# A change to a kernel

A Trainium2 kernel in raw Bass. Each change is traced through the code before it is run; then its result is given, and at the end why.

## The inputs

From the reference program:

~~~python
D_MODEL = 1024
BATCH = 1
SEQ = 256
DEPTH = 2
DEC_BATCH = 1
DEC_SEQ = 64
PAST_LEN = 512
CHUNK = 64
N_A_LAYERS = DEPTH // 2
N_B_LAYERS = DEPTH - N_A_LAYERS
N_DENSE = (DEPTH + 1) // 2
N_MOE = DEPTH // 2
GDN_HEADS = 8
GDN_DK = 128
GDN_DV = 128
GDN_QK_W = GDN_HEADS * GDN_DK
GDN_V_W = GDN_HEADS * GDN_DV
GDN_CONV_DIM = 2 * GDN_QK_W + GDN_V_W
GDN_IN_W = GDN_CONV_DIM + GDN_V_W + 2 * GDN_HEADS
CONV_W = 4
FOX_HEADS = 16
FOX_HEAD_DIM = D_MODEL // FOX_HEADS
FOX_W = FOX_HEADS * FOX_HEAD_DIM
KV_PROJ_W = 2 * FOX_W + FOX_HEADS
Q_BLOCK = 128
D_FF = 2816
N_EXPERTS = 8
TOP_K = 2
D_FF_EXPERT = 2816
NORM_EPS = 1e-6
kernel_name = "yoco_gdn_fox_stream_step"
~~~

The reference program's inputs, by name, type and shape:

~~~text
x_prompt: float32 [1, 256, 1024]
x_sample: float32 [1, 64, 1024]
c_prompt: float32 [1, 1024]
c_sample: float32 [1, 1024]
cache_k: float32 [1, 512, 16, 64]
cache_v: float32 [1, 512, 16, 64]
cache_logf: float32 [1, 512, 16]
state_delta: float32 [1, 1, 8, 128, 128]
state_conv: float32 [1, 1, 3, 3072]
ada_w: float32 [2, 1024, 6144]
ada_b: float32 [2, 6144]
pre_mix_g: float32 [2, 1024]
post_mix_g: float32 [2, 1024]
pre_ffn_g: float32 [2, 1024]
post_ffn_g: float32 [2, 1024]
gdn_w_in: float32 [1, 1024, 4112]
gdn_conv_w: float32 [1, 4, 3072]
gdn_a_log: float32 [1, 8]
gdn_dt_bias: float32 [1, 8]
gdn_o_gain: float32 [1, 128]
gdn_w_out: float32 [1, 1024, 1024]
kv_norm_g: float32 [1024]
kv_ada_w: float32 [1024, 2048]
kv_ada_b: float32 [2048]
kv_w: float32 [1024, 2064]
kv_b_f: float32 [16]
fox_w_q: float32 [1, 1024, 1024]
fox_w_o: float32 [1, 1024, 1024]
ffn_w_gate: float32 [1, 1024, 2816]
ffn_w_up: float32 [1, 1024, 2816]
ffn_w_down: float32 [1, 2816, 1024]
moe_router_w: float32 [1, 1024, 8]
moe_router_b: float32 [1, 8]
moe_w_gate: float32 [1, 8, 1024, 2816]
moe_w_up: float32 [1, 8, 1024, 2816]
moe_w_down: float32 [1, 8, 2816, 1024]
~~~

## The kernel

This version passes the check below. Parts that the changes do not touch are left out, as marked.

~~~python
import numpy as np
import concourse.bass as bass
import concourse.mybir as mybir
from concourse.alu_op_type import AluOpType as ALU
from contextlib import ExitStack
F32 = mybir.dt.float32
F32R = mybir.dt.float32r
I32 = mybir.dt.int32
U32 = mybir.dt.uint32
ACT = mybir.ActivationFunctionType
AX = mybir.AxisListType
P = 128
D = 1024
KT = D // P
TP, TS = 256, 64
T = TP + TS
STREAMS = ((0, TP), (TP, TS))
TOKEN_TILES = ((0, 128), (128, 128), (256, 64))
# ... lines 19 to 24 left out
FH, FD = 16, 64
# ... lines 26 to 31 left out
SPL = 3
# ... lines 33 to 43 left out
    def __init__(self, sem):
        self.sem, self.n = sem, 0
    def take(self, count):
        before = self.n
        self.n += count
        return before
class Serial:
    def __init__(self, sem):
        self.sem, self.n = sem, 0
# ... lines 53 to 86 left out
        _, name, k0, kts, c0, n = UP[j]
# ... lines 88 to 126 left out
    before = {first["ffn_up"]: ADA_EARLY, first["kv_w"]: ADA_EARLY + 1}
# ... lines 128 to 137 left out
class Kernel:
    def __init__(self, nc, ctx, i, o):
# ... lines 140 to 147 left out
        sb = self.sb
        self.raw = sb("raw", [P, RAW, SLAB])
        self.x_flat, self.y_flat = sb("xT", [P, 3 * D]), sb("yT", [P, 3 * D])
        self.xT, self.yT = (t[:, 0:KT * T].rearrange("p (k n) -> p k n", k=KT) for t in (self.x_flat, self.y_flat))
        self.x_tok, self.y_tok = (t[:].rearrange("p (t n) -> p t n", t=3) for t in (self.x_flat, self.y_flat))
        self.ident = sb("ident", [P, P])
        self.eps = sb("eps", [P, 1])
        self.ones = sb("ones", [P, P])
        self.tri_incl = sb("tri_incl", [P, P])
        self.tri_strict = sb("tri_strict", [P, P])
# ... lines 158 to 164 stand in the diff
        self.ps = [ctx.enter_context(nc.psum_tensor(f"bank{b}", [P, 512], F32)) for b in range(8)]
        self.raw_full = [self.sem(f"raw_full{s}") for s in range(RAW)]
        self.raw_split = self.sem("raw_split")
        self.hi_ready = self.sem("hi_ready")
        self.split_read = self.sem("split_read")
        self.ada_full = [self.sem(f"ada_full{s}") for s in range(2 * SPL)]
# ... lines 171 to 175 left out
        self.sig = {n: Signal(self.sem(f"mix_{n}")) for n in ("scaled", "added", "squared", "summed", "part", "logs", "root", "coef",
                                                              "times", "by_act", "by_dve", "hi", "lo", "crossed", "grown", "old", "turned", "copied")}
        self.half_copied, self.half_turned = self.sig["copied"].sem, self.sig["turned"].sem
        self.sig["copied"].take(1), self.sig["turned"].take(1)
        self.rstd = self.x_flat[:, KT * T:KT * T + T]
# ... lines 181 to 187 stand in the diff
        self.late_in = self.sem("late_in")
        self.emptied, self.emptied_count = self.sem("emptied"), 0
        self.GAINS = {"pre_mix": 0, "post_mix": 16, "pre_ffn": 32, "post_ffn": 48, "kv": 64}
    def sb(self, name, shape, dt=F32):
        return self.ctx.enter_context(self.nc.sbuf_tensor(name, shape, dt))
    def sem(self, name):
        return self.ctx.enter_context(self.nc.semaphore(name))
    def split_buffers(self, stack, name):
        self.w_hi, self.w_lo = (stack.enter_context(self.nc.sbuf_tensor(f"{part}_{name}", [P, SPL, SLAB], F32R, side="right", align_bytes=128))
# ... lines 197 to 200 left out
    def slab_view(self, t, slot, words, cols, kts, width):
        return t[:, slot, 0:kts * width].rearrange("p (k n) -> p k n", k=kts)[:, :, words:words + cols]
# ... lines 203 to 209 left out
    def load_next(self, sp):
        p = self.loaded
        if p >= RAW:
            kind, n = self.ring[p - RAW]
            sp.wait_ge(self.raw_split if kind == "w" else self.ada_read, n + 1)
# ... lines 215 to 218 left out
        else:
            for words, cols, kts, src in self.slabs[n]:
                width = sum(part[1] for part in self.slabs[n])
                sp.dma_start(self.slab_view(self.raw, p % RAW, words, cols, kts, width), src).then_inc(full, 16)
# ... lines 223 to 242 left out
    def split_lo(self, dve, n):
# ... lines 244 to 246 left out
        w_hi, w_lo = self.halves_of(n)
# ... lines 248 to 277 left out
        for _ in range(min(count, self.ada_total - self.ada_done[eng])):
# ... lines 279 to 316 left out
    def first_pe(self, pe, n):
        part, j = divmod(n, ADA_GROUP // 2)
        block, half = FIRST_BLOCKS[n // 2], n % 2
        bank = (self.ps[0], self.ps[7])[part]
# ... lines 321 to 325 left out
    def first_turn(self, pe, part):
        pe.wait_ge((self.half_copied, self.ada_copied)[part], 1)
        bank = (self.ps[0], self.ps[6])[part]
# ... lines 329 to 334 left out
    def first_dve(self, dve, part):
        dve.wait_ge((self.half_turned, self.ada_turned)[part], 1)
        bank, blocks = (self.ps[0], self.ps[6])[part], slice(part, 4, 2)
# ... lines 338 to 341 left out
    def three(self, pe, out, w_hi, w_lo, x_hi, x_lo, start, stop):
        pe.matmul(out, w_hi, x_hi, start=start, stop=False)
        pe.matmul(out, w_hi, x_lo, start=False, stop=False)
        return pe.matmul(out, w_lo, x_hi, start=False, stop=stop)
    def store(self, eng, q, dst, src):
        eng.dma_start(dst, src).then_inc(self.stores[q], 16)
        self.n_store[q] += 16
    def x_normed(self, kt, s):
        return self.ps[1 + kt // 2][:, kt % 2 * TP:kt % 2 * TP + TP] if s == 0 else self.ps[5][:, kt * TS:(kt + 1) * TS]
    def gain(self, name, layer=0):
        c = self.GAINS[name] + KT * layer
        return self.vec_b[:, c:c + KT]
    def mod_tiles(self, layer, which):
        c = which * KT + (layer * (N_ADA + 2 * KT))
        return self.mod[:, c:c + KT, :]
SH_M, SC_M, GT_M, SH_F, SC_F, GT_F = range(6)
KV_MOD = N_ADA
def setup_phase(k):
    nc, i = k.nc, k.i
    x_tok = k.y_tok
    with nc.sbuf_tensor("row_squares", [P, D], F32) as row_squares, \
# ... lines 363 to 366 left out
            nc.sbuf_tensor("x_squares", [P, 3], F32) as ss, nc.sbuf_tensor("x_diag", [P, 3, P], F32) as diag, \
            nc.semaphore("rows_in") as rows_in, nc.semaphore("first_in") as first_in, nc.semaphore("x_root") as root, nc.semaphore("x_diag_ready") as diag_ready, \
            nc.semaphore("small_in") as small_in, nc.semaphore("const_ready") as const_ready, \
            nc.semaphore("turned") as turned, nc.semaphore("copied") as copied, \
            nc.semaphore("c_cleared") as cleared, nc.semaphore("c_ready") as cond_ready, nc.Block() as block:
# ... lines 372 to 379 left out
        def other(dst, src):
            late.append((dst, src))
# ... lines 382 to 391 left out
        rows(rows_a[48:64], i["kv_ada_b"].rearrange("(r c) -> r c", c=P))
        rows(rows_a[64:112], i["ada_b"][1].rearrange("(r c) -> r c", c=P))
# ... lines 394 to 400 stand in the diff
        for dst, name in ((k.a_log, "gdn_a_log"), (k.dt_bias, "gdn_dt_bias")):
            for c in range(2):
                other(dst[:, H * c:H * c + H], i[name][0].partition_broadcast(P))
            for part in range(2):
                other(dst[TS * part:TS * part + TS, 2 * H:GC], i[name][0, 4 * part:4 * part + 4].partition_broadcast(TS))
        turns = [([rows_b[:]], 89, k.vec_b[:].unsqueeze(1), 89)]
        for t, (t0, nt) in enumerate(TOKEN_TILES):
# ... lines 408 to 415 left out
        def _(sp):
            for n in range(ADA_GROUP // 2):
                k.ada_load(sp, n)
            k.load_through(sp, ADA_GROUP // 2)
# ... lines 420 to 446 left out
        def _(pe):
            def turn(n):
                ins, width, _, _ = turns[n]
                if n >= 2:
                    pe.wait_ge(copied, n - 1)
                for q, src in enumerate(ins):
                    last = pe.transpose(k.ps[6 + n % 2][:, q * width:(q + 1) * width], src, k.ident[0:src.shape[0], 0:src.shape[0]])
                last.then_inc(turned, 1)
# ... lines 455 to 475 left out
        def _(act):
# ... lines 477 to 495 left out
            run(act.activation(ss[:], ss[:], ACT.Ln, scale=1.0 / D, bias=k.eps[:]))
            act.activation(ss[:], ss[:], ACT.Exp, scale=-0.5).then_inc(root, 1)
            k.first_act(act, 0)
            k.ahead_hi(act, 0)
# ... lines 500 to 505 stand in the diff
            for rs in (slice(0, TS), slice(TS, P)):
# ... lines 507 to 513 stand in the diff
                src = k.ps[6 + n % 2][:, 0:len(ins) * width].rearrange("p (q n) -> p q n", n=inner)
                dve.tensor_copy(dst, src).then_inc(copied, 1)
            for n in range(n_first):
# ... lines 517 to 523 left out
            dve.wait_ge(copied, len(turns))
# ... lines 525 to 529 left out
class Renewal:
    def __init__(self, k, gain, scale, shift, halves=True, residual=True, router=False):
        self.k, self.gain, self.scale, self.shift, self.hi, self.lo = k, gain, scale, shift, None, None
# ... lines 533 to 535 left out
        take = {n: s.take for n, s in k.sig.items()}
# ... lines 537 to 550 left out
        sig = self.k.sig
# ... lines 552 to 558 left out
        k, sig = self.k, self.k.sig
# ... lines 560 to 565 left out
        k, sig = self.k, self.k.sig
# ... lines 567 to 599 left out
        for kt in range(self.n_act):
# ... lines 601 to 606 left out
        for kt in range(self.n_act, KT):
            self.scale_dve(dve, kt)
    def act(self, act):
        k, sig = self.k, self.k.sig
# ... lines 611 to 621 left out
        for kt in range(1, KT):
# ... lines 623 to 628 left out
        k, sig = self.k, self.k.sig
# ... lines 630 to 649 left out
        for kt in range(self.n_act, KT):
            self.scale_dve(dve, kt)
        for kt in range(4, KT):
# ... lines 653 to 665 left out
    def __init__(self, k, src, hi, lo):
        self.k, self.src, self.hi, self.lo = k, src, hi, lo
        self.hi0, self.lo0 = k.sig["hi"].take(KT), k.sig["lo"].take(KT)
# ... lines 669 to 673 left out
        for kt in range(KT):
            act.activation(self.hi[:, kt, :], self.src[:, kt, :], ACT.Copy).then_inc(self.k.sig["hi"].sem, 1)
    def dve(self, dve):
        for kt in range(KT):
            dve.wait_ge(self.k.sig["hi"].sem, self.hi0 + kt + 1)
            dve.tensor_tensor(self.lo[:, kt, :], self.src[:, kt, :], self.hi[:, kt, :], ALU.subtract).then_inc(self.k.sig["lo"].sem, 1)
def mixed_phase(k, n0, n_slabs, n_k, x_hi, x_lo, gate, gain, sums, renewal, row_out=None, modulation=False):
    nc, sig = k.nc, k.sig
    groups = n_slabs // len(n_k)
    emptied, emptied0 = k.emptied, k.emptied_count
    k.emptied_count += 2 * KT
    take = {n: sig[n].take for n in sig}
# ... lines 686 to 694 left out
        grown = (sums[:, 4, 0:T], sums[:, 5, 0:T])
# ... lines 696 to 713 left out
            def bank_free(tile):
                if tile >= 6:
                    pe.wait_ge(emptied, emptied0 + 2 * (tile - 5))
            def old_sums():
                pe.wait_ge(sig["old"].sem, old0 + 2 * KT - 1)
# ... lines 719 to 727 left out
            def aside(s, step):
                if s == n_slabs - 1 and step == n_k[-1]:
                    old_sums()
                begin_modulation(s, step)
            dense_tiles(k, pe, n0, n_slabs, n_k, x_hi, x_lo, k.ps[0:6], bank_free, half_done=sig["part"].sem, aside=aside)
            modulate(1)
            pe.wait_ge(sig["summed"].sem, summed0 + KT - 2)
            pe.matmul(sum_bank, k.ones[:], y_sum, start=True, stop=False)
            pe.wait_ge(sig["squared"].sem, squared0 + KT)
            pe.matmul(sum_bank, k.ones[:], k.squares[:, (KT - 1) % 2, :], start=False, stop=True).then_inc(sig["part"].sem, 1)
            modulate(1)
            pe.wait_ge(sig["crossed"].sem, crossed0 + KT)
            pe.matmul(cross_bank, k.ones[:], cross_sum, start=True, stop=True)
            pe.wait_ge(sig["grown"].sem, grown0 + KT - 1)
            pe.matmul(grown_bank, k.ones[:], grown_sum, start=True, stop=True).then_inc(sig["part"].sem, 1)
# ... lines 743 to 748 left out
                    act.wait_ge(sig["part"].sem, part0 + 1)
# ... lines 750 to 752 left out
                    act.wait_ge(sig["summed"].sem, summed0 + t - 2)
                if t == 0:
                    act.wait_ge(sig["old"].sem, old0 + 2 * KT - 1)
                act.activation(y_sum if t == 0 else k.squares[:, t % 2, :], bank[:, 0:T], ACT.Square).then_inc(sig["squared"].sem, 1)
# ... lines 757 to 760 left out
                    act.wait_ge(sig["grown"].sem, grown0 + t - 2)
# ... lines 762 to 768 left out
                act.activation(k.yT[:, kt, :] if kt else old_sum, k.xT[:, kt, :], ACT.Square).then_inc(sig["old"].sem, 1)
# ... lines 770 to 778 left out
            act.wait_ge(sig["part"].sem, part0 + 2)
            run(act.activation(r_y, sum_bank, ACT.Ln, scale=1.0 / D, bias=k.eps[:]))
            act.activation(r_y, r_y, ACT.Exp, scale=-0.5).then_inc(sig["root"].sem, 1)
            act.wait_ge(sig["crossed"].sem, crossed0 + KT + 1)
# ... lines 783 to 789 left out
                    dve.wait_ge(sig["squared"].sem, squared0 + t + 1)
                    if t >= 2:
                        dve.wait_ge(sig["summed"].sem, summed0 + t - 1)
                    dve.tensor_tensor(y_sum, y_sum, k.squares[:, t % 2, :], ALU.add).then_inc(sig["summed"].sem, 1)
                dve.wait_ge(emptied, emptied0 + 2 * t + 1)
                if t == 0:
                    dve.tensor_tensor(cross_sum, k.yT[:, t, :], k.xT[:, t, :], ALU.mult).then_inc(sig["crossed"].sem, 1)
                else:
                    dve.wait_ge(sig["crossed"].sem, crossed0 + t)
                    run(dve.tensor_tensor(cross, k.yT[:, t, :], k.xT[:, t, :], ALU.mult))
                    dve.tensor_tensor(cross_sum, cross_sum, cross, ALU.add).then_inc(sig["crossed"].sem, 1)
# ... lines 801 to 803 left out
                        dve.wait_ge(sig["grown"].sem, grown0 + t - 1)
                    dve.tensor_tensor(grown_sum, grown_sum, grown[t % 2], ALU.add).then_inc(sig["grown"].sem, 1)
# ... lines 806 to 819 left out
                        dve.wait_ge(sig["old"].sem, old0 + KT + kt - 1)
                        dve.tensor_tensor(old_sum, old_sum, k.yT[:, kt, :], ALU.add).then_inc(sig["old"].sem, 1)
# ... lines 822 to 825 left out
            dve.wait_ge(sig["part"].sem, part0 + 3)
# ... lines 827 to 830 left out
            dve.tensor_scalar(cross, cross, 0.0, None, ALU.max).then_inc(sig["crossed"].sem, 1)
            run(add_grown(k, dve, slice(0, 2)))
def dense_tiles(k, pe, n0, n_slabs, n_k, x_hi, x_lo, banks, bank_free, x_ready=None, aside=None, half_done=None):
# ... lines 834 to 837 left out
        w_hi, w_lo = (k.half_view(half, 256, n_k[g]) for half in k.halves_of(m))
# ... lines 839 to 872 left out
    nc, n0, n_slabs = k.nc, k.first["w_in"], 16
# ... lines 874 to 881 left out
            nc.semaphore("rows_kept") as rows_kept, nc.sbuf_tensor("gate_a", [P, 2, GC], F32) as ta, \
# ... lines 883 to 888 left out
        def _(sp):
            for n in range(n0 + 3, n0 + n_slabs):
                if n == n0 + RAW + 1:
                    for dst, src in k.late:
                        sp.dma_start(dst, src).then_inc(k.late_in, 16)
                k.load_through(sp, k.at(n))
        @block.tensor
        def _(pe):
            def bank_free(tile):
                if tile - 6 >= QKV_T:
                    pe.wait_ge(z_ready, tile - 5 - QKV_T)
                elif tile >= 6:
                    pe.wait_ge(xp_ready, tile - 5)
# ... lines 902 to 991 left out
                                      k.gain("pre_mix")[:, tiles].unsqueeze(2).to_broadcast([P, KT // 2, 2]), ALU.mult))
# ... lines 993 to 1027 left out
        def _(pool):
            for t in range(QKV_T):
                if t >= 4:
                    pool.wait_ge(conv_done, t - 3)
                pool.memset(xp[:, t % 4, 0:3], 0.0)
                pool.tensor_copy(xp[:, t % 4, TP + 3:TP + 6], k.conv_cols[:, t, 4:7]).then_inc(xp_ctx, 1)
                pool.wait_ge(xp_ready, t + 1)
                pool.tensor_copy(last_rows[:, t, 0:3], xp[:, t % 4, TP:TP + 3])
                pool.tensor_copy(last_rows[:, t, 3:6], xp[:, t % 4, T + 3:T + 6]).then_inc(rows_kept, 1)
# ... lines 1037 to 1039 left out
    sig = k.sig
    squared, squared0 = sig["squared"].sem, sig["squared"].take(pieces)
    summed, summed0 = sig["summed"].sem, sig["summed"].take(pieces)
# ... lines 1043 to 1047 left out
        def _(sp):
            for n in range(ADA_GROUP, ADA_GROUP + 2 * SPL):
                k.ada_load(sp, n)
        @block.scalar
        def _(act):
            act.preload_act_table_set(LOG_EXP)
            for j in range(pieces):
                act.wait_ge(summed, summed0 + j + 1)
                act.activation(inv[:, j, :], k.ps[1 + j % 4][:], ACT.Ln, bias=k.eps[:]).then_inc(logs, 1)
            for j in range(pieces):
                act.wait_ge(logs, logs0 + j + 1)
                act.activation(inv[:, j, :], inv[:, j, :], ACT.Exp, scale=-0.5).then_inc(root, 1)
            k.ada_act(act, 5)
        @block.tensor
        def _(pe):
            for j in range(pieces):
                pe.wait_ge(squared, squared0 + j + 1)
                if j >= 4:
                    pe.wait_ge(logs, logs0 + j - 3)
                pe.matmul(k.ps[1 + j % 4][:], k.ones[:], sq[:, j % 4, :], start=True, stop=True).then_inc(summed, 1)
            k.ada_pe(pe, 5)
# ... lines 1069 to 1081 left out
def delta_phase(k, qkv, lnb, g, oT, z_silu, hi, lo, last_rows):
# ... lines 1083 to 1088 left out
    with ExitStack() as mem:
        def sb(name, shape):
            return mem.enter_context(nc.sbuf_tensor(name, shape, F32))
# ... lines 1092 to 1105 left out
        gc_sum, nb_ready, gcol_exp, ug_ready, rows_done = (sem(n) for n in (
            "gc_sum", "nb_ready", "gcol_exp", "ug_ready", "rows_done"))
# ... lines 1108 to 1117 left out
        sig = k.sig
        squared, squared0 = sig["squared"].sem, sig["squared"].take(5)
        gated, gated0 = sig["added"].sem, sig["added"].take(5)
        summed, summed0 = sig["summed"].sem, sig["summed"].take(5)
# ... lines 1122 to 1127 left out
        block = mem.enter_context(nc.Block())
        b = k.ps
        U = (0, 1, 2)
        S = 2
# ... lines 1132 to 1157 left out
        def by64(bank, nh=H):
# ... lines 1159 to 1222 left out
            def turn(u, src, banks):
                for h in range(H):
                    if u < S:
                        last = pe.transpose(by128(banks[h // 4])[:, h % 4, :], src[:, h, :], k.ident[:])
                    else:
                        rs, j = part_of(h)
                        last = pe.matmul(by128(banks[0])[rs, j, :], src[:, h, :], k.ident[:], start=True, stop=True)
                return last
# ... lines 1231 to 1564 left out
        def _(act):
# ... lines 1566 to 1646 left out
            def high(n):
                act.wait_ge(scaled, scaled0 + n + 1)
                act.activation(piece(hi, n), piece(oT, n), ACT.Copy).then_inc(hi_done, 1)
# ... lines 1650 to 1669 left out
def copy_phase(k, n0, n_slabs, n_k, x_hi, x_lo, dst, scale=1.0, renewal=None, rows=None, caches=None, modulation=False):
    nc = k.nc
    groups = n_slabs // len(n_k)
    emptied, emptied0 = k.emptied, k.emptied_count
    k.emptied_count += 2 * groups
    with nc.Block() as block:
        @block.sync
        def _(sp):
            if caches is not None:
# ... lines 1679 to 1685 stand in the diff
        @block.tensor
        def _(pe):
# ... lines 1688 to 1693 stand in the diff
                        None if renewal is None else (lambda kt: renewal.high_ready(pe, kt), lambda kt: renewal.ready(pe, kt)),
                        aside=modulated(k, pe) if modulation else rows.turns(pe) if rows is not None else None)
        @block.scalar
        def _(act):
            def finish(group):
                act.wait_ge(k.split_read, n0 + (group + 1) * len(n_k))
                for t in (2 * group, 2 * group + 1):
                    act.activation(dst[:, t, :], k.ps[t % 6][:, 0:T], ACT.Copy, scale=scale).then_inc(emptied, 1)
# ... lines 1702 to 1707 stand in the diff
                k.ahead_hi(act, n0 + s + AHEAD)
                if s == 0 and modulation:
                    k.ada_act(act, ADA_GROUP + 1)
            finish(groups - 1)
        @block.gpsimd
        def _(pool):
            if caches is not None:
                renewal.ready(pool, KT - 1)
                caches.pool(pool)
# ... lines 1717 to 1730 left out
def ffn_up_phase(k, h_hi, h_lo, a_hi, a_lo, renewal):
    nc, n0, n_slabs = k.nc, k.first["ffn_up"], FT
    with nc.sbuf_tensor("gate_silu", [P, 2, T], F32) as gs, \
            nc.semaphore("gate_ready") as gate_ready, nc.semaphore("a_ready") as a_ready, \
            nc.semaphore("a_hi_ready") as hi_ready, nc.semaphore("a_lo_ready") as lo_ready, nc.Block() as block:
        a32 = (k.rstd, k.y_flat[:, KT * T:KT * T + T])
        @block.sync
        def _(sp):
            k.load_through(sp, k.at(n0 + n_slabs - 1) + RAW)
        @block.tensor
        def _(pe):
            def bank_free(tile):
                if tile >= 6:
                    pe.wait_ge(a_ready, (tile - 6) // 2 + 1)
            k.ada_pe(pe, 1)
            dense_tiles(k, pe, n0, n_slabs, [KT], h_hi, h_lo, k.ps[0:6], bank_free,
                        (lambda kt: renewal.high_ready(pe, kt), lambda kt: renewal.ready(pe, kt)), aside=modulated(k, pe))
        @block.scalar
        def _(act):
# ... lines 1750 to 1754 left out
            def high(f):
                act.wait_ge(a_ready, f + 1)
                act.activation(a_hi[:, f, :], a32[f % 2], ACT.Copy).then_inc(hi_ready, 1)
# ... lines 1758 to 1770 left out
        def _(dve):
# ... lines 1772 to 1782 left out
            for s in range(n_slabs):
# ... lines 1784 to 1787 left out
                    k.ada_dve(dve, ADA_GROUP + 1)
                if s >= 1:
# ... lines 1790 to 1807 stand in the diff
        def turn_bank(n):
            return k.ps[7 - n % 2]
        @block.sync
        def _(sp):
            k.load_through(sp, k.at(n0 + n_slabs - 1) + RAW)
            sp.wait_ge(ready, 1)
            k.store(sp, 0, k.o["logf"][0][0].rearrange("(t p) h -> p t h", p=P), logf[:, 0:2, :])
            k.store(sp, 0, k.o["logf"][1][0], logf[0:TS, 2, :])
            sp.wait_ge(sums_kept, 1)
            sp.dma_start(neg_far, neg_rows[0:FH, TP:TP + PAST]).then_inc(caches_in, 16)
        @block.tensor
        def _(pe):
# ... lines 1820 to 1826 left out
            def sums(n):
                if n == 0:
                    pe.wait_ge(ready, 1)
                    pe.wait_ge(copied, copied0 + 4)
                if n < 2:
                    rows(own_sums[:, n * P:(n + 1) * P], prompt_wide, n)
                elif n < 6:
# ... lines 1834 to 1839 stand in the diff
                elif n == 1:
                    pe.wait_ge(pre, 1)
                elif n == 4:
# ... lines 1843 to 1845 left out
                t, half = divmod(n, 2)
                for q in range(4):
# ... lines 1848 to 1898 stand in the diff
            def copy(n):
                t, half = divmod(n, 2)
                dve.wait_ge(turned, turned0 + n + 1)
                dve.tensor_copy(k_past_t[:, 4 * half:4 * half + 4, t * P:(t + 1) * P],
                                turn_bank(n)[:].rearrange("p (q n) -> p q n", q=4)).then_inc(copied, 1)
            run(dve.memset(logf[:], 0.0))
            run(dve.memset(wide, 0.0))
            dve.wait_ge(caches_in, 32)
# ... lines 1907 to 1909 left out
            dve.wait_ge(lf_done, 1)
# ... lines 1911 to 1923 left out
            dve.wait_ge(sums_done, 1)
            dve.tensor_scalar(neg_rows[:, 0:TP], own_sums[:, 0:TP], -1.0, None, ALU.mult)
            dve.tensor_scalar(neg_rows[:, TP + PAST:TP + KEYS_S], own_sums[:, TP:T], -1.0, None, ALU.mult)
            dve.tensor_scalar(neg_rows[:, TP:TP + PAST], past_sums[:, 0:PAST], -1.0, None, ALU.mult).then_inc(sums_kept, 1)
# ... lines 1928 to 1930 left out
KEYS_S = PAST + TS
class FarBias:
    def __init__(self, space, far, first, rest):
        self.space = space.rearrange("p t (h n) -> p (t h) n", n=PAST)
        self.far = far.rearrange("(p two) n -> two p n", two=2)
        self.first, self.rest = first, rest
# ... lines 1937 to 1942 left out
        for part, rs in enumerate((slice(0, FD), slice(FD, P))):
            sp.dma_start(self.space[rs, c0:c0 + p1 - p0, :],
                         self.far[part, p0:p1, :].unsqueeze(0).to_broadcast([FD, p1 - p0, PAST])).then_inc(arrived, 16)
    def ready(self, dve, p):
        if p == 0:
# ... lines 1948 to 1956 stand in the diff
        t, half = divmod(n, 2)
        t0, nt = TOKEN_TILES[t]
        if n >= 2:
            pe.wait_ge(self.copied, self.copied0 + n - 1)
        for q in range(4):
            last = pe.transpose(self.k.ps[6 + n % 2][0:nt, q * P:(q + 1) * P], self.k_new[:, 4 * half + q, t0:t0 + nt], self.k.ident[:])
        last.then_inc(self.turned, 1)
    def dve(self, dve, n):
        t, half = divmod(n, 2)
        nt = TOKEN_TILES[t][1]
        dve.wait_ge(self.turned, self.turned0 + n + 1)
        dve.tensor_copy(self.k_rows[0:nt, t, half * 512:(half + 1) * 512], self.k.ps[6 + n % 2][0:nt, :]).then_inc(self.copied, 1)
# ... lines 1969 to 1974 stand in the diff
    def store(self, sp, name, rows):
        k, o = self.k, self.k.o
        k.store(sp, 0, o[name][0][0].rearrange("(t p) h d -> p t (h d)", p=P), rows[:, 0:2, :])
# ... lines 1978 to 1983 stand in the diff
        self.far_bias.load(sp, 2, FPAIRS, self.far_bias.rest)
FPAIRS = FH // 2
C_NEW = 6 * P
C_PAST = C_NEW + TS
SCORES = C_PAST + PAST
T_PAST, T_NEW = 6 * P, 6 * P + PAST
def attention_phase(k, qT, k_new, k_past, v_new, v_past, caches_in, neg_rows, far_bias, mask, o_hi, o_lo, slots, cleared_in, n_next):
    nc = k.nc
    with ExitStack() as mem:
        def sb(name, shape):
            return mem.enter_context(nc.sbuf_tensor(name, shape, F32))
        def sem(name):
            return mem.enter_context(nc.semaphore(name))
        sc, zero, zeroed = sb("scores", [P, 3, SCORES]), sb("zero_row", [P, D]), sem("zeroed")
# ... lines 1998 to 2000 left out
        turned, turned_copied, mixed = sem("p_turned"), sem("p_copied"), sem("mixed")
# ... lines 2002 to 2012 left out
        def _(sp):
            sp.wait_ge(caches_in, 80)
            sp.dma_start(v_past[:], k.i["cache_v"][0].rearrange("(t p) h d -> p t (h d)", p=P)).then_inc(caches_in, 16)
            sp.wait_ge(far_bias.rest, 32)
            sp.wait_ge(zeroed, 1)
            sp.dma_start(slots.rearrange("(n p) d -> p n d", p=P),
                         zero[:].unsqueeze(1).to_broadcast([P, NE * SLOTS // P, D])).then_inc(cleared_in, 16)
            sp.wait_ge(cleared_in, 48)
        @block.gpsimd
        def _(pool):
            pool.memset(zero[:], 0.0).then_inc(zeroed, 1)
        @block.tensor
        def _(pe):
# ... lines 2026 to 2046 left out
            def turn(p):
                pe.wait_ge(normed, p + 1)
                s = sc[:, p % 3, :]
                for part in range(2):
                    for j in range(3):
                        pe.transpose(b[4 + part][:, j * P:(j + 1) * P], s[:, (3 * part + j) * P:(3 * part + j + 1) * P], k.ident[:])
                for j in range(PAST // P):
                    pe.transpose(b[6][:, j * P:(j + 1) * P], s[:, C_PAST + j * P:C_PAST + (j + 1) * P], k.ident[:])
                pe.transpose(b[5][0:TS, 3 * P:4 * P], s[:, C_NEW:C_PAST], k.ident[:]).then_inc(turned, 1)
# ... lines 2056 to 2100 left out
                def take(out, scores, bias, so_far, lowest):
                    return dve.tensor_tensor_reduce(out, scores, bias, -1.0, so_far, ALU.add, ALU.min, lowest)
# ... lines 2103 to 2182 left out
    def __init__(self, k, past_k, past_logf, mask, v_new, caches_in):
        self.k, self.past_k, self.past_logf, self.mask, self.v_new, self.caches_in = k, past_k, past_logf, mask, v_new, caches_in
# ... lines 2185 to 2202 left out
    def sb(name, shape, dt=F32):
        return mem.enter_context(nc.sbuf_tensor(name, shape, dt))
# ... lines 2205 to 2428 left out
            def turn(r, e, c):
                pe.wait_ge(a_done, silus(r, e, c) + 1)
                if e or c >= 2:
                    pe.wait_ge(a_lo_done, silus(r, e, c) - 1)
                for q in range(CHUNKS[c][1] // P):
                    last = pe.transpose(TB[c % 2][:, q * P:(q + 1) * P], a32[:, c % 2, q * P:(q + 1) * P], k.ident[:])
                last.then_inc(turned, 1)
# ... lines 2436 to 2663 left out
            def keep(r, e):
                dve.wait_ge(k.split_read, r * ROUND_SLABS + (n0 + (e + 1) * EXPERT_SLABS))
                if e >= 2:
                    dve.wait_ge(out_sent[e % 2], sent(r, e))
                dve.tensor_copy(out[:, e % 2, 512:1024], DB[1][:]).then_inc(out_high, 1)
# ... lines 2669 to 2732 left out
    def __init__(self, k, done):
        self.k, self.done = k, done
        self.sums = k.wlf[:, 1, 0:4]
        self.scaled0, self.whole0, self.root0 = (k.sig[n].take(c) for n, c in (("scaled", 3), ("added", 3), ("root", 3)))
        self.told, self.told0 = k.sig["squared"].sem, k.sig["squared"].take(6)
        self.summed, self.summed0 = k.sig["summed"].sem, k.sig["summed"].take(2)
        self.squared, self.squared0 = k.sig["logs"].sem, k.sig["logs"].take(1)
        self.gated, self.gated0 = k.sig["times"].sem, k.sig["times"].take(3)
        self.junk = k.raw[:, 0:2, :].rearrange("p a n -> p (a n)")[:, 0:3 * D].rearrange("p (t n) -> p t n", t=3)
        self.rows = k.raw[:, 2:4, :].rearrange("p a n -> p (a n)")[:, 0:3 * D].rearrange("p (t n) -> p t n", t=3)
# ... lines 2743 to 2797 left out
def build(nc, i, o):
    ctx = ExitStack()
    with ctx:
        k = Kernel(nc, ctx, i, o)
        squares = ctx.enter_context(ExitStack())
        k.squares = squares.enter_context(nc.sbuf_tensor("squares", [P, 3, T], F32))
# ... lines 2804 to 2821 left out
        with ExitStack() as gdn:
            def sb(name, shape, dt=F32):
                return gdn.enter_context(nc.sbuf_tensor(name, shape, dt))
# ... lines 2825 to 2833 left out
            with nc.sbuf_tensor("lnb", [P, GC], F32) as lnb, nc.sbuf_tensor("g", [P, GC], F32) as g:
                with ExitStack() as s:
                    h32 = k.yT
                    h_hi, h_lo = parts(s, "h_mix0")
# ... lines 2838 to 2854 left out
        with ExitStack() as s:
            a_hi, a_lo = parts(s, "ffn_act", FT)
            with ExitStack() as s2:
                h_hi, h_lo = parts(s2, "h_ffn0")
# ... lines 2859 to 2861 left out
            mixed_phase(k, k.first["ffn_down"], 12, [8, 8, 6], a_hi, a_lo, k.mod_tiles(0, GT_F), k.gain("post_ffn", 0),
                        s.enter_context(nc.sbuf_tensor("ffn_sums", [P, 6, T], F32)), to_kv, modulation=True)
        slots = nc.dram_tensor("slot_rows_far", (NE * SLOTS, D), F32).ap()
        with ExitStack() as s:
            def sb(name, shape, dt=F32):
                return s.enter_context(nc.sbuf_tensor(name, shape, dt))
            h_hi, h_lo = parts(s, "h_one")
            cleared_in = s.enter_context(nc.semaphore("cleared_in"))
            k_new, v_new = sb("k_new", [P, KT, T]), sb("v_new", [P, 3, D])
            neg_rows, neg_far = sb("neg_rows", [P, TP + KEYS_S]), nc.dram_tensor("neg_rows_far", (FH, PAST), F32).ap()
# ... lines 2872 to 2887 stand in the diff
            sb("past_place", [P, 2 * SLAB])
            halves = sb("w_early", [P, 2, SLAB], F32R)
            k.placed[n_o] = (halves[:, 0, :], halves[:, 1, :])
            k.split_limit = n_o + 1
            with ExitStack() as s2:
                v_past = s2.enter_context(nc.sbuf_tensor("v_past", [P, PAST // P, D], F32))
# ... lines 2894 to 2898 left out
        with ExitStack() as s:
            def sb(name, shape, dt=F32):
                return s.enter_context(nc.sbuf_tensor(name, shape, dt))
# ... lines 2902 to 2904 left out
            scattered_in, y_in = s.enter_context(nc.semaphore("scattered_in")), [s.enter_context(nc.semaphore(f"y_in{t}")) for t in range(3)]
            k.x_tok, k.y_tok = k.y_tok, k.x_tok
            moe_phase(k, s, to_router, k.yT, h_tok, row, w, idx_f, idx, rounds, slots, scattered_in, y_in,
                         Final(k, s.enter_context(nc.semaphore("y_done"))), s.enter_context(nc.semaphore("gates_ready")))
# ... lines 2909 to 2917 left out
~~~

## The check

Each version is built for the chip and then run in the instruction-level simulator with its race detector on. The run must end, and the outputs must be finite and agree with the reference within bounds. A version can fail by a data race, a semaphore race, a deadlock, NaN or inf, wrong values, a read of memory that it has not written, or a refusal by the build. The simulator fills memory that was never written with NaN and refuses most reads of bytes that still belong to an earlier tile. The race detector takes semaphore waits and drains, with what follows from them, as order. Queue order serves between TensorE's matmuls and transposes, except in the row-tile case below; on another engine it does not order a compute instruction's write after an earlier compute instruction's read, whatever the distance. It also counts as data races, when nothing orders them, two engines on one PSUM bank and 32-partition quadrant, reads included; two matmuls from different row tiles of one tiling mode into one bank and quadrant; and two Pool instructions in which different Q7 cores both read or both write the same 16 partitions, the cores being counted from each operand's start partition. A wait on an engine's compute instruction covers its earlier compute instructions. Most reads of SBUF or PSUM bytes last written under another tensor's name are refused, padding included.

## Change 1, to the kernel above

~~~diff
--- before.py
+++ after.py
@@ -158,7 +158,8 @@
         self.mod = sb("mod", [P, 2 * N_ADA + 2 * KT, 2])
         self.vec_b = sb("vec_b", [P, 89])
         self.coef = sb("coef", [P, KT, 2])
-        self.wlf = sb("wlf", [P, KT, FH])
+        self.wlf_pad = sb("wlf", [P, KT + 1, FH])
+        self.wlf = self.wlf_pad[:, 0:KT, :]
         self.w_router = sb("w_router", [P, KT, NE])
         self.b_router = sb("b_router", [P, NE])
         self.b_forget = sb("b_forget", [P, FH])
@@ -181,7 +182,8 @@
         self.coef_next = sb("coef_next", [P, KT, 2])
         self.router_by_coef = sb("router_by_coef", [P, KT, 2, NE])
         self.vec_a = self.x_flat[:, KT * T + T + 8:KT * T + T + 120]
-        self.ada_sum = self.x_flat[:, KT * T + T + 120:KT * T + T + 128]
+        self.row_sum = self.x_flat[:, KT * T + T + 120:KT * T + T + 136]
+        self.ada_sum = self.row_sum[:, 0:8]
         self.mask = self.y_flat[:, KT * T:KT * T + 2 * P]
         self.stores = [self.sem("stores")]
         self.n_store = [0]
@@ -394,7 +396,7 @@
         rows(conv_rows[:, 0, :], i["gdn_conv_w"][0].rearrange("t (q c) -> (t q) c", c=P))
         rows(conv_rows[0:3 * QKV_T, 1, :], i["state_conv"][0, 0].rearrange("t (q c) -> (t q) c", c=P))
         other(k.wba[:], i["gdn_w_in"][0].rearrange("(k p) n -> p k n", p=P)[:, :, 4 * D:GDN_IN])
-        other(k.wlf[:], i["kv_w"].rearrange("(k p) n -> p k n", p=P)[:, :, 2 * D:2 * D + FH])
+        other(k.wlf, i["kv_w"].rearrange("(k p) n -> p k n", p=P)[:, :, 2 * D:2 * D + FH])
         other(k.w_router[:], i["moe_router_w"][0].rearrange("(k p) n -> p k n", p=P))
         other(k.b_router[:], i["moe_router_b"][0].partition_broadcast(P))
         other(k.b_forget[:], i["kv_b_f"].partition_broadcast(P))
@@ -500,6 +502,7 @@
         @block.vector
         def _(dve):
             dve.memset(ss[:], 1.0)
+            dve.memset(k.wlf_pad[:, KT, :], 0.0)
             dve.memset(k.c_pad[:], 0.0).then_inc(cleared, 1)
             dve.wait_ge(const_ready, 1)
             run = k.dve_chain.on(dve)
@@ -507,7 +510,7 @@
                 last = dve.tensor_copy(k.tri_half[rs, :], k.tri_incl[rs, rs])
             run(last)
             dve.tensor_scalar(k.neg_mask[:], k.tri_half[:], 1.0, -MASKED, ALU.subtract, ALU.mult)
-            dve.tensor_reduce(k.ada_sum[:], k.ident[:].rearrange("p (j c) -> p c j", c=32)[:, 0:8, :], AX.X, ALU.add)
+            dve.tensor_reduce(k.row_sum[:], k.ident[:].rearrange("p (j c) -> p c j", c=32)[:, 0:FH, :], AX.X, ALU.add)
             def copy(n):
                 ins, width, dst, inner = turns[n]
                 dve.wait_ge(turned, n + 1)
@@ -1679,7 +1682,6 @@
                 caches.sp(sp)
             if rows is not None:
                 rows.far_bias.load(sp, 0, 2, rows.far_bias.first)
-                rows.store(sp, "v", rows.v_new)
             k.load_through(sp, k.at(n0 + n_slabs - 1) + RAW)
             if rows is not None:
                 rows.sp(sp)
@@ -1688,6 +1690,8 @@
             def bank_free(tile):
                 if tile >= 6:
                     pe.wait_ge(emptied, emptied0 + tile - 5)
+                if rows is not None:
+                    rows.values.bank_free(pe, tile)
             if modulation:
                 k.ada_pe(pe, 1)
             dense_tiles(k, pe, n0, n_slabs, n_k, x_hi, x_lo, k.ps[0:6], bank_free,
@@ -1702,6 +1706,9 @@
             if renewal is not None:
                 renewal.act(act)
             k.ahead_hi(act, n0 + AHEAD - 1)
+            if rows is not None:
+                rows.values.keep(act, KT - 2)
+                rows.values.keep(act, KT - 1)
             for s in range(n_slabs):
                 if s >= 1 and s % len(n_k) == 0:
                     finish(s // len(n_k) - 1)
@@ -1790,18 +1797,19 @@
                     low(s - 1)
             product(n_slabs - 1)
             low(n_slabs - 1)
-def value_phase(k, h_hi, h_lo, h32, v_new, logf, past_logf, neg_rows, neg_far, past_k, k_past_t, caches_in, query):
+def value_phase(k, h_hi, h_lo, h32, v_new, logf, past_logf, neg_rows, neg_far, past_k, k_past_t, caches_in, query, turns):
     nc, n0, n_slabs = k.nc, k.first["kv_w2"], 4
-    emptied, emptied0 = k.emptied, k.emptied_count
-    k.emptied_count += n_slabs
     with nc.sbuf_tensor("lf_t", [P, 3, FH], F32) as lt, \
             nc.semaphore("lf_done") as lf_done, nc.semaphore("lf_pre") as pre, nc.semaphore("lf_ln") as ln_ready, \
             nc.semaphore("lf_ready") as ready, nc.semaphore("sums_done") as sums_done, nc.semaphore("sums_kept") as sums_kept, \
             nc.Block() as block:
         turned, turned0 = k.sig["turned"].sem, k.sig["turned"].take(8)
         copied, copied0 = k.sig["copied"].sem, k.sig["copied"].take(8)
+        rows_done, rows_done0, rows_kept, rows_kept0 = k.sig["grown"].sem, k.sig["grown"].take(1), k.sig["old"].sem, k.sig["old"].take(1)
         wide = k.squares[:].rearrange("p a n -> p (a n)")[:, 0:7 * P].rearrange("p (t n) -> p t n", n=P)
         logits = k.ps[6][:, 0:3 * FH].rearrange("p (t h) -> p t h", h=FH)
+        lf_rows, forget = k.ps[7][:, 0:T], k.wlf_pad[:].rearrange("p k h -> p (k h)")
+        lf_kept = neg_rows[:, 0:T]
         own_sums, past_sums = k.ps[6][:, 0:T], k.ps[7]
         prompt_wide = [(wide[:, 4, :], P), (wide[:, 5, :], P)]
         sample_wide = [(wide[:, t, :], P) for t in range(PAST // P)] + [(wide[0:TS, 6, :], TS)]
@@ -1834,6 +1842,18 @@
                     rows(past_sums[:, (n - 2) * P:(n - 1) * P], sample_wide, n - 2)
                 elif n == 6:
                     rows(own_sums[:, TP:T], sample_wide, 4).then_inc(sums_done, 1)
+            def forget_rows(part):
+                for q in range(4):
+                    kt = 4 * part + q
+                    last = pe.matmul(lf_rows[32 * q:32 * q + 32, :], forget[:, FH * kt:FH * kt + 32], h32[:, kt, :], start=(part == 0),
+                                     stop=(part == 1))
+                if part:
+                    last.then_inc(rows_done, 1)
+            def forget_logits():
+                pe.wait_ge(rows_kept, rows_kept0 + 1)
+                for t, (t0, nt) in enumerate(TOKEN_TILES):
+                    last = pe.matmul(logits[0:nt, t, :], lf_kept[:, t0:t0 + nt], k.row_sum, start=True, stop=True)
+                last.then_inc(lf_done, 1)
             def turn(n):
                 if n == 0:
                     pe.wait_ge(caches_in, 32)
@@ -1848,51 +1868,53 @@
                     last = pe.transpose(turn_bank(n)[:, q * P:(q + 1) * P], past_k[:, t, (4 * half + q) * P:(4 * half + q + 1) * P],
                                         k.ident[:])
                 last.then_inc(turned, 1)
-            for s in range(n_slabs):
-                m = n0 + s
-                pe.wait_ge(k.raw_split, m + 1)
-                if s >= 2:
-                    pe.wait_ge(emptied, emptied0 + s - 1)
-                w_hi = k.slab_view(k.w_hi, m % SPL, 0, 256, KT, 256)
-                w_lo = k.slab_view(k.w_lo, m % SPL, 0, 256, KT, 256)
-                for t, (t0, nt) in enumerate(TOKEN_TILES):
-                    for kt in range(KT):
-                        x_hi, x_lo = h_hi[:, kt, t0:t0 + nt], h_lo[:, kt, t0:t0 + nt]
-                        last = k.three(pe, k.ps[3 * (s % 2) + t][0:nt, 0:256], x_hi, x_lo, w_hi[:, kt, :], w_lo[:, kt, :],
-                                       start=(kt == 0), stop=(kt == KT - 1))
-                        if t == 2 and kt == KT - 1:
-                            last.then_inc(k.split_read, 1)
-                        step = t * KT + kt
-                        if s == 0:
-                            last = pe.matmul(logits[0:nt, t, :], h32[:, kt, t0:t0 + nt], k.wlf[:, kt, :], start=(kt == 0),
-                                             stop=(kt == KT - 1))
-                            if t == 2 and kt == KT - 1:
-                                last.then_inc(lf_done, 1)
-                        elif s == 2 and step % 3 == 2:
-                            sums(step // 3)
-                        elif s % 2 and step % 6 == 5:
-                            turn(4 * (s // 2) + step // 6)
+            def bank_free(tile):
+                if tile >= 4:
+                    pe.wait_ge(turns.taken, turns.taken0 + tile - 3)
+            def aside(s, step):
+                if s == 0 and step in (1, 3):
+                    forget_rows(step // 2)
+                elif s == 0 and step == KT + 6:
+                    forget_logits()
+                if s >= 1 and step in (5, 9):
+                    turns.pe(pe, 2 * s - 2 + (step == 9))
+                if s == 2 and step % 2 == 0:
+                    sums(step // 2)
+                elif s % 2 and step % 4 == 3:
+                    turn(4 * (s // 2) + step // 4)
+            dense_tiles(k, pe, n0, n_slabs, [KT], h_hi, h_lo, k.ps[0:4], bank_free, aside=aside)
         @block.scalar
         def _(act):
             run = k.act_chain.on(act)
             def finish(s):
                 act.wait_ge(k.split_read, n0 + s + 1)
-                for t, (t0, nt) in enumerate(TOKEN_TILES):
-                    last = act.activation(v_new[0:nt, t, s * 256:(s + 1) * 256], k.ps[3 * (s % 2) + t][0:nt, 0:256], ACT.Copy)
-                last.then_inc(emptied, 1)
+                if s == n_slabs - 1:
+                    act.wait_ge(sums_done, 1)
+                for t in (2 * s, 2 * s + 1):
+                    turns.take(act, t, k.ps[t % 4])
             k.ahead_hi(act, n0 + AHEAD - 1)
             for s in range(n_slabs):
                 if s >= 1:
                     finish(s - 1)
                 k.ahead_hi(act, n0 + s + AHEAD)
+                if s == 0:
+                    act.wait_ge(rows_done, rows_done0 + 1)
+                    act.activation(lf_kept, lf_rows, ACT.Copy).then_inc(rows_kept, 1)
                 if s == 1:
                     act.wait_ge(pre, 1)
                     run(act.activation(lt[:], logf[:], ACT.Abs))
                     run(act.activation(lt[:], lt[:], ACT.Exp, scale=-1.0))
                     act.activation(lt[:], lt[:], ACT.Ln, bias=1.0).then_inc(ln_ready, 1)
+                if s >= 1:
+                    turns.keep(act, 2 * s - 2)
+                    turns.keep(act, 2 * s - 1)
                 if s == 2:
                     query.early_act(act)
             finish(n_slabs - 1)
+        @block.gpsimd
+        def _(pool):
+            pool.wait_ge(turns.turned, turns.turned0 + 2 * n_slabs - 2)
+            pool.memset(v_new[TS:P, 2, 3 * 256:D], 0.0)
         @block.vector
         def _(dve):
             run = k.dve_chain.on(dve)
@@ -1948,9 +1970,40 @@
             dve.wait_ge(self.first, 80)
         elif p == 2:
             dve.wait_ge(self.rest, 32)
+class ValueRows:
+    def __init__(self, k, v_new):
+        self.k, self.v_new = k, v_new
+        (self.taken, self.turned, self.kept), (self.taken0, self.turned0, self.kept0) = zip(
+            *((k.sig[name].sem, k.sig[name].take(KT)) for name in ("squared", "summed", "crossed")))
+        spare = k.squares[:].rearrange("p a n -> p (a n)")
+        self.by_column = [(v_new[:, j % 2, 3 * 256:D], v_new[:, 2, 3 * 256 + P * (j % 2):3 * 256 + P * (j % 2) + TS]) for j in range(KT - 2)]
+        self.by_column += [(spare[:, T * j:T * j + TP], spare[:, T * j + TP:T * j + T]) for j in range(2)]
+    def bank(self, j):
+        return self.k.ps[4 + j % 2]
+    def take(self, act, j, bank):
+        prompt, sample = self.by_column[j]
+        if 2 <= j < KT - 2:
+            act.wait_ge(self.turned, self.turned0 + j - 1)
+        act.activation(prompt, bank[:, 0:TP], ACT.Copy)
+        act.activation(sample, bank[:, TP:T], ACT.Copy).then_inc(self.taken, 1)
+    def pe(self, pe, j):
+        prompt, sample = self.by_column[j]
+        pe.wait_ge(self.taken, self.taken0 + j + 1)
+        if j >= 2:
+            pe.wait_ge(self.kept, self.kept0 + j - 1)
+        for t in range(2):
+            pe.transpose(self.bank(j)[:, t * P:(t + 1) * P], prompt[:, t * P:(t + 1) * P], self.k.ident[:])
+        pe.transpose(self.bank(j)[0:TS, TP:TP + P], sample, self.k.ident[:]).then_inc(self.turned, 1)
+    def keep(self, act, j):
+        act.wait_ge(self.turned, self.turned0 + j + 1)
+        act.activation(self.v_new[:, 0:2, P * j:P * j + P], self.bank(j)[:, 0:TP].rearrange("p (t n) -> p t n", n=P), ACT.Copy)
+        act.activation(self.v_new[0:TS, 2, P * j:P * j + P], self.bank(j)[0:TS, TP:TP + P], ACT.Copy).then_inc(self.kept, 1)
+    def bank_free(self, pe, tile):
+        if 4 <= tile < 6:
+            pe.wait_ge(self.kept, self.kept0 + KT - 5 + tile)
 class KeyRows:
-    def __init__(self, k, k_new, k_rows, v_new, far_bias):
-        self.k, self.k_new, self.k_rows, self.v_new, self.far_bias = k, k_new, k_rows, v_new, far_bias
+    def __init__(self, k, k_new, k_rows, values, far_bias):
+        self.k, self.k_new, self.k_rows, self.values, self.far_bias = k, k_new, k_rows, values, far_bias
         self.turned, self.copied = k.sig["turned"].sem, k.sig["copied"].sem
         self.turned0, self.copied0 = k.sig["turned"].take(6), k.sig["copied"].take(6)
     def pe(self, pe, n):
@@ -1969,6 +2022,8 @@
     def turns(self, pe):
         at = {(0, 2 * KT - 1): (0, 1), (1, 3): (2,), (1, 6): (3,), (1, 12): (4,), (1, 2 * KT - 1): (5,)}
         def after(s, step):
+            if s == 0 and step in (2, 4):
+                self.values.pe(pe, KT - 3 + step // 2)
             for n in at.get((s, step), ()):
                 self.pe(pe, n)
         return after
@@ -1978,6 +2033,8 @@
         k.store(sp, 0, o[name][1][0].rearrange("p h d -> p (h d)"), rows[0:TS, 2, :])
     def sp(self, sp):
         k = self.k
+        sp.wait_ge(self.values.kept, self.values.kept0 + KT)
+        self.store(sp, "v", self.values.v_new)
         sp.wait_ge(self.copied, self.copied0 + 6)
         self.store(sp, "k", self.k_rows)
         sp.wait_ge(k.stores[0], k.n_store[0])
@@ -2872,16 +2929,17 @@
             mask = k.mask
             past_logf, logf = sb("past_logf", [P, PAST // P, FH]), sb("logf", [P, 3, FH])
             caches_in = s.enter_context(nc.semaphore("caches_in"))
+            values = ValueRows(k, v_new)
             past = s.enter_context(ExitStack())
             past_k, k_past = (past.enter_context(nc.sbuf_tensor(name, [P, 2 * SLAB], F32)) for name in ("past_k", "k_past_t"))
             past_k, k_past = past_k[:].rearrange("p (t n) -> p t n", n=D), k_past[:].rearrange("p (k n) -> p k n", n=PAST)
             copy_phase(k, k.first["kv_w"], 4, [KT], h_hi, h_lo, k_new, renewal=to_kv.into(h_hi, h_lo),
                        caches=Caches(k, past_k, past_logf, mask, v_new, caches_in), modulation=True)
             value_phase(k, h_hi, h_lo, k.yT, v_new, logf, past_logf, neg_rows, neg_far, past_k, k_past, caches_in,
-                        Renewal(k, k.gain("pre_mix", 1), k.mod_tiles(1, SC_M), k.mod_tiles(1, SH_M), False, False))
+                        Renewal(k, k.gain("pre_mix", 1), k.mod_tiles(1, SC_M), k.mod_tiles(1, SH_M), False, False), values)
             far_bias = FarBias(past_k[:], neg_far, caches_in, cleared_in)
             copy_phase(k, k.first["w_q"], 4, [KT], h_hi, h_lo, k.yT, scale=FD ** -0.5, renewal=Halves(k, k.yT, h_hi, h_lo),
-                       rows=KeyRows(k, k_new, past_k[:, 0:3, :], v_new, far_bias))
+                       rows=KeyRows(k, k_new, past_k[:, 0:3, :], values, far_bias))
             split.close()
             past.close()
             n_o = k.first["w_o"]
~~~

### Trace

1. Hunks in order.
 - `wlf_pad` is [P, 9, 16]; `wlf` becomes its view over k 0..7.
 - `row_sum` takes x_flat columns 3000..3015 and `ada_sum` its first 8.
 - Setup: the `k.wlf` DMA, a DVE memset of the pad, and a reduce of 16 columns.
 - `copy_phase`: the v store moves into `rows.sp`, `bank_free` gains `values.bank_free`, ACT gains `keep(6)` and `keep(7)`.
 - `value_phase`: `dense_tiles` on banks 0..3, forget logits through bank 7, transposes through banks 4 and 5, `emptied` dropped, a Pool memset of v_new.
 - `ValueRows`: 8 counts each of squared, summed, crossed. `KeyRows` and the call sites follow.

2. Is the 32-wide weight slice in bounds and written? For kt=7, `forget[:, 112:144]` ends at 9*16 = 144. Columns 0..127 come from the DMA and 128..143 from `dve.memset(k.wlf_pad[:, KT, :], 0.0)`, the same tensor and disjoint bytes. The memset precedes the incremented `c_pad` memset and the setup block's end. The growth is 64 bytes per partition.

3. Is the forget sum right? `forget_rows(0)` writes quadrant q with kt=q, start True; `forget_rows(1)` adds kt=4+q, stop True. The Trainium skill's PSUM page clears has_written per bank and quadrant, so the four starts in bank 7 do not clear one another. All have K=128, so only the column tile differs. Row 32q+h holds the partial for head h; rows 32q+16..31 hold finite products with the next k's weights. `row_sum` column c is the sum over j of ident[p, 32j+c], which is 1 where p mod 32 = c, c<16. The logits matmul therefore sums the four wanted rows and multiplies the others by zero. Token pieces 128, 128, 64 go to disjoint columns of bank 6, each one matmul with start and stop.

4. `row_sum` reaches column 3016 of 3072; `vec_a` ends at 3000. The added columns 3008..3015 meet no printed user. `lf_kept` is neg_rows 0..319, which is scratch until the DVE writes `neg_rows[:, 0:TP]` after `sums_done`, far behind `forget_logits` on PE.

5. Bank 7: ACT waits `rows_done`, copies, increments `rows_kept`; PE waits that in `forget_logits` at s=0 step 14, before `turn(0)` at s=1 step 3 writes bank 7. `turn(1)` writes bank 6 only after `pre`. Sums start at s=2 step 0 after `copied0 + 4`. Turns run at steps 3, 7, 11, 15: n=0..3 at s=1 and 4..7 at s=3. Sums at even steps give n=0..7, where n=7 matches no printed branch and n=6 increments `sums_done`. The bank changes hands in order.

6. Can PE at step 14 hang on ACT? ACT first runs `ahead_hi(n0 + AHEAD)`, then waits `rows_done`, given at step 3. If that split needed slab n0's slot released, PE could not release it before step 15. AHEAD is not printed. SPL is 3, and the loop calls `ahead_hi(n0+s+AHEAD)` after `finish(s-1)`, which proves slabs through n0+s-1 read; AHEAD=2 fits exactly, needing slab n0-1. No printed line shows a cycle.

7. The dense loop: 4 slabs, 2 tiles each, tile t in bank t % 4 on the ACT side. Whether `dense_tiles` indexes by the list's length is left out. Tile 4 waits taken 1, tile 5 taken 2, tile 7 taken 4, each the take of tile-4. That covers ACT's read before PE's rewrite.

8. Run the transposes.
 - s=1 step 5: `pe(0)` waits taken 1, supplied by `finish(0)` after slab 0. Step 9: `pe(1)`, taken 2. ACT then does keep(0), keep(1).
 - s=2: ACT `finish(1)` takes 2 and 3, waiting turned 1 and 2, so the scratch is read before it is overwritten. PE `pe(2)` waits taken 3, kept 1.
 - s=3: `finish(2)` takes 4, 5; `pe(4)` waits taken 5, kept 3; keep(4), keep(5).
 - `finish(3)` takes 6 and 7 from banks 2 and 3.
 
 Nothing in this chain waits on a later member. PE at s=3 now also needs ACT past `query.early_act`; its waits are left out.

9. Does scratch overlap final data? Takes 0..5 use v_new columns 768..1023, and keeps 0..5 write columns up to 767. Columns 6 and 7 land in squares 0..319 and 320..639, which `wide` also holds. `finish(3)` first has `act.wait_ge(sums_done, 1)`; PE's reads of `wide` are finished then, and DVE's writes came before them through `ready`. The keeps of 6 and 7 come in the next phase, after the scratch's readers.

10. Rows 64..127 of v_new tile 2 received scratch from the sample writes. Pool waits turned 6, so the transposes 0..5 have read them, and zeros `v_new[TS:P, 2, 768:1024]`. The later keeps touch rows 0..63 only. No ACT write remains there, and no stale values stay in the padding.

11. Next phase: PE at s=0 step 2 runs `pe(6)` (taken 7, kept 5), at step 4 `pe(7)` (kept 6), into banks 4 and 5. ACT does `renewal.act` first, so PE's operands are not held up by `keep(6)`. `bank_free(4)` waits kept0+7 and `bank_free(5)` kept0+8: exactly keeps 6 and 7. KeyRows stays on banks 6 and 7. The v store waits kept0+8, and the final wait on stores counts it.

12. Shapes: a transpose of [128, 64] gives [64, 128] at bank columns 256..383; `keep` reads [128, 2, 128] and [64, 128]. Transposes take F32 v_new or squares with F32 ident. Pool touches SBUF only.

13. Signal order: ValueRows reserves squared, summed and crossed before the query Renewal is made. If that Renewal took one of them, its counts would interleave; its constructor is left out, and the printed users are other phases. `emptied` is neither counted nor incremented in `value_phase` now, so later bases agree.

14. Weighing: no printed line yields a fault. The riskiest new access is the write of squares while `wide` lives there, closed by the `sums_done` wait; next is the v_new padding, closed by the Pool memset. The remaining doubt lies in unseen lines: AHEAD, `early_act`, Renewal's takes. The forecast is a pass, with a hang as the likeliest failure.

Verdict before the run: it passes the check (chance of passing: 77 in 100).

### Result

The version passed the check. It also gave the right result on a Trainium2 chip.

## Why change 1 passed

A near version failed with a data race:

~~~text
RaceCondition: Single-core race (core 0)
READ(v_new) without proper synchronization with prior op WRITE(v_new) which is Activation instruction #519, but this READ is only synchronized with Activation instructions through #518.
Prior Instruction I-7688 : ACT Activation wait:S[split_read]>=59 out=[dt.float32@v_new_set+768:[[3072, 128], [1, 256]]] in=[dt.float32@bank0_set:[[512, 128], [1, 256]], 0, 1, 0] func=ActivationFunctionType.Copy 
[cut]
~~~

From that version to this one (the hunks that bear on the fault; 7 others are left out):

~~~diff
--- before.py
+++ after.py
@@ -1873,5 +1871,5 @@
             def bank_free(tile):
                 if tile >= 4:
-                    pe.wait_ge(emptied, emptied0 + tile - 3)
+                    pe.wait_ge(turns.taken, turns.taken0 + tile - 3)
             def aside(s, step):
                 if s == 0 and step in (1, 3):
@@ -1894,5 +1892,5 @@
                     act.wait_ge(sums_done, 1)
                 for t in (2 * s, 2 * s + 1):
-                    turns.take(act, t, k.ps[t % 4]).then_inc(emptied, 1)
+                    turns.take(act, t, k.ps[t % 4])
             k.ahead_hi(act, n0 + AHEAD - 1)
             for s in range(n_slabs):
@@ -1974,6 +1972,8 @@
             dve.wait_ge(self.rest, 32)
 class ValueRows:
-    def __init__(self, k, v_new, turned, kept):
-        self.k, self.v_new, self.turned, self.kept = k, v_new, turned, kept
+    def __init__(self, k, v_new):
+        self.k, self.v_new = k, v_new
+        (self.taken, self.turned, self.kept), (self.taken0, self.turned0, self.kept0) = zip(
+            *((k.sig[name].sem, k.sig[name].take(KT)) for name in ("squared", "summed", "crossed")))
         spare = k.squares[:].rearrange("p a n -> p (a n)")
         self.by_column = [(v_new[:, j % 2, 3 * 256:D], v_new[:, 2, 3 * 256 + P * (j % 2):3 * 256 + P * (j % 2) + TS]) for j in range(KT - 2)]
@@ -1984,21 +1984,22 @@
         prompt, sample = self.by_column[j]
         if 2 <= j < KT - 2:
-            act.wait_ge(self.turned, j - 1)
+            act.wait_ge(self.turned, self.turned0 + j - 1)
         act.activation(prompt, bank[:, 0:TP], ACT.Copy)
-        return act.activation(sample, bank[:, TP:T], ACT.Copy)
+        act.activation(sample, bank[:, TP:T], ACT.Copy).then_inc(self.taken, 1)
     def pe(self, pe, j):
         prompt, sample = self.by_column[j]
+        pe.wait_ge(self.taken, self.taken0 + j + 1)
         if j >= 2:
-            pe.wait_ge(self.kept, j - 1)
+            pe.wait_ge(self.kept, self.kept0 + j - 1)
         for t in range(2):
             pe.transpose(self.bank(j)[:, t * P:(t + 1) * P], prompt[:, t * P:(t + 1) * P], self.k.ident[:])
         pe.transpose(self.bank(j)[0:TS, TP:TP + P], sample, self.k.ident[:]).then_inc(self.turned, 1)
     def keep(self, act, j):
-        act.wait_ge(self.turned, j + 1)
+        act.wait_ge(self.turned, self.turned0 + j + 1)
         act.activation(self.v_new[:, 0:2, P * j:P * j + P], self.bank(j)[:, 0:TP].rearrange("p (t n) -> p t n", n=P), ACT.Copy)
         act.activation(self.v_new[0:TS, 2, P * j:P * j + P], self.bank(j)[0:TS, TP:TP + P], ACT.Copy).then_inc(self.kept, 1)
     def bank_free(self, pe, tile):
         if 4 <= tile < 6:
-            pe.wait_ge(self.kept, KT - 5 + tile)
+            pe.wait_ge(self.kept, self.kept0 + KT - 5 + tile)
 class KeyRows:
     def __init__(self, k, k_new, k_rows, values, far_bias):
~~~

The fragile place is the scratch that passes from ACT to TensorE. `turns.take` has ACT write two pieces of a v column block into `v_new` (for blocks 6 and 7, into `k.squares`), and `pe` transposes those bytes later. The engines run independently, so a wait must order the read. Here `pe.wait_ge(self.taken, self.taken0 + j + 1)` does so, and `take` increments `self.taken` on its second activation, which covers the first.

The near version had ACT increment `emptied` after the same writes, but its `pe` waited only on `kept`, and only for j >= 2. Its `bank_free` waited on `emptied` from tile 4 on, which starts slab 2. Transposes 0 and 1 stand in slab 1 at steps 5 and 9, ahead of that wait.

The message fits: the unordered write is an activation from bank0 to `v_new` at offset 768, 256 wide, with `split_read` as its wait. That is likely the prompt half of take 0, since take 4, the other use of bank 0 with that target, first waits on `turned`. The message, which is cut here, does not show the reading instruction; likely it is the first transpose of `pe(0)`. The rule, that inside a block a read needs a wait covering another engine's write, comes from the message and the code.

The trace in hindsight. The forecast was right. Step 8 decided it: it has `pe(0)` wait for taken 1 and `pe(1)` for taken 2, which is the order the near version lacked. Step 14 ranked the squares scratch and the `v_new` padding above this hand-over, although the near version broke at the hand-over. 

Steps 6, 7, 8 and 13 leaned on left-out lines: AHEAD, the bank indexing of `dense_tiles`, the waits of `early_act`, and what Renewal takes. The pass settles the doubts of a hang, a race or interleaved counts there, in the simulator; the right result on the chip was reported separately. Recounted: Pool waits for 2 * 4 - 2 = 6 transposes, and `values.bank_free` waits for counts 7 and 8 of `kept`, which are `keep(6)` and `keep(7)`.

To carry over. When a change stages data in SBUF from ACT for TensorE to read, find the wait in front of the first reads themselves; a wait that guards bank reuse in a later slab does not order reads issued before it.
